# A change to a kernel

A Trainium2 kernel in raw Bass. Each change is traced through the code before it is run; then its result is given, and at the end why.

## The inputs

From the reference program:

~~~python
D_MODEL = 1024
BATCH = 1
SEQ = 512
DEPTH = 1
D_MIX = D_MODEL
D_RG = D_MIX // 2
D_SC = D_MIX - D_RG
RG_HEADS = 8
RG_HEAD_DIM = D_RG // RG_HEADS
RG_CONV = 4
RG_C = 8.0
SC_GROUPS = 8
SC_CONV = 3
D_IN_PROJ = 2 * D_RG + 3 * D_SC
N_GROUPS = 4
EXPERTS_PER_GROUP = 8
N_EXPERTS = N_GROUPS * EXPERTS_PER_GROUP
TOP_K = 2
D_EXPERT = D_MODEL // 4
LN_EPS = 1e-5
DEEPNORM_ALPHA = (2 * DEPTH) ** 0.25
DEEPNORM_BETA = (8 * DEPTH) ** -0.25
kernel_name = "hymba_rglru_shortconv_hmoe_deepnorm"
_drawn_inputs = setup_inputs
def setup_inputs(seed: int = 0) -> dict:
    key = jax.random.key(seed)
    ks = jax.random.split(key, 24)
    f32 = jnp.float32
    nrm = lambda k, shape, scale: jax.random.normal(k, shape, f32) * scale
    x = jax.random.normal(ks[0], (BATCH, SEQ, D_MODEL), f32)
    w_in = nrm(ks[1], (D_MODEL, D_IN_PROJ), D_MODEL ** -0.5)
    rg_conv_w = nrm(ks[2], (RG_CONV, D_RG), RG_CONV ** -0.5)
    rg_conv_b = nrm(ks[3], (D_RG,), 0.02)
    rg_gate_a_w = nrm(ks[4], (RG_HEADS, RG_HEAD_DIM, RG_HEAD_DIM), RG_HEAD_DIM ** -0.5)
    rg_gate_a_b = nrm(ks[5], (D_RG,), 0.02)
    rg_gate_x_w = nrm(ks[6], (RG_HEADS, RG_HEAD_DIM, RG_HEAD_DIM), RG_HEAD_DIM ** -0.5)
    rg_gate_x_b = nrm(ks[7], (D_RG,), 0.02)
    u = jax.random.uniform(ks[8], (D_RG,), f32, 0.9, 0.999)
    sq = u ** (1.0 / RG_C)
    rg_lambda = jnp.log(sq) - jnp.log1p(-sq)
    sc_conv_w = nrm(ks[9], (SC_CONV, D_SC), SC_CONV ** -0.5)
    w_out = nrm(ks[10], (D_MIX, D_MODEL), D_MIX ** -0.5) * DEEPNORM_BETA
    ln1_g = 1.0 + nrm(ks[11], (D_MODEL,), 0.02)
    ln1_b = nrm(ks[12], (D_MODEL,), 0.02)
    router_group_w = nrm(ks[13], (D_MODEL, N_GROUPS), D_MODEL ** -0.5)
    router_group_b = nrm(ks[14], (N_GROUPS,), 0.01)
    router_expert_w = nrm(ks[15], (D_MODEL, N_EXPERTS), D_MODEL ** -0.5)
    router_expert_b = nrm(ks[16], (N_EXPERTS,), 0.01)
    exp_w_gate = nrm(ks[17], (N_EXPERTS, D_MODEL, D_EXPERT), D_MODEL ** -0.5)
    exp_w_up = nrm(ks[18], (N_EXPERTS, D_MODEL, D_EXPERT), D_MODEL ** -0.5)
    exp_w_down = nrm(ks[19], (N_EXPERTS, D_EXPERT, D_MODEL), D_EXPERT ** -0.5) * DEEPNORM_BETA
    ln2_g = 1.0 + nrm(ks[20], (D_MODEL,), 0.02)
    ln2_b = nrm(ks[21], (D_MODEL,), 0.02)
    return {"x": x, "w_in": w_in, "rg_conv_w": rg_conv_w, "rg_conv_b": rg_conv_b,
            "rg_gate_a_w": rg_gate_a_w, "rg_gate_a_b": rg_gate_a_b,
            "rg_gate_x_w": rg_gate_x_w, "rg_gate_x_b": rg_gate_x_b,
            "rg_lambda": rg_lambda, "sc_conv_w": sc_conv_w, "w_out": w_out,
            "ln1_g": ln1_g, "ln1_b": ln1_b,
            "router_group_w": router_group_w, "router_group_b": router_group_b,
            "router_expert_w": router_expert_w, "router_expert_b": router_expert_b,
            "exp_w_gate": exp_w_gate, "exp_w_up": exp_w_up, "exp_w_down": exp_w_down,
            "ln2_g": ln2_g, "ln2_b": ln2_b}
def setup_inputs(seed=0):
    import zlib
    import numpy as np
    out = dict(_drawn_inputs(seed))
    spreads = {}
    factors = {'rg_gate_a_b': 36.758,
     'rg_gate_x_b': 35.302,
     'router_group_b': 18.269,
     'router_expert_b': 8.0,
     'ln2_g': 8.72,
     'ln2_b': 8.116}
    for name, (base, spread) in spreads.items():
        noise = np.random.default_rng([zlib.crc32(name.encode()), seed]).standard_normal(out[name].shape)
        drawn = base * np.exp(spread * noise) if base else spread * noise
        out[name] = __import__('jax').numpy.asarray(drawn.astype(out[name].dtype))
    for name, factor in factors.items():
        out[name] = (out[name] * factor).astype(out[name].dtype)
    return out
~~~

## The kernel

This version passes the check below. Parts that the changes do not touch are left out, as marked.

~~~python
from contextlib import ExitStack
import concourse.bass as bass
from concourse import mybir
F32 = mybir.dt.float32
F32R = mybir.dt.float32r
BF16 = mybir.dt.bfloat16
F16 = mybir.dt.float16
U32 = mybir.dt.uint32
I32 = mybir.dt.int32
ALU = mybir.AluOpType
ACT = mybir.ActivationFunctionType
AX = mybir.AxisListType.X
P = 128
BLOCK = 64
LAID = 6
RING = LAID + 2
ROWS = 8
TOP_K = 2
RG_C = 8.0
LN_EPS = 1e-5
ALPHA = 2.0 ** 0.25
# ... lines 22 to 25 left out
WARM_UP_COUNTS = 30
WARM_UP_FIRST = 8
LOG_TERMS = 9
# ... lines 29 to 34 stand in the diff
    rg_lambda, sc_conv_w, w_out, ln1_g, ln1_b, router_group_w, router_group_b,
    router_expert_w, router_expert_b, exp_w_gate, exp_w_up, exp_w_down, ln2_g, ln2_b, out,
):
    _, T, D = x.shape
    RG_TAPS, D_RG = rg_conv_w.shape
    SC_TAPS, D_SC = sc_conv_w.shape
    N_GROUPS = router_group_w.shape[1]
    N_EXP, _, F = exp_w_gate.shape
    PER_GROUP = N_EXP // N_GROUPS
    NR = N_GROUPS + N_EXP
    TT = T // P
    KT = D // P
    CT = D_RG // P
    H = D // 2
    CHUNK = 2048
    WCOLS = CHUNK // KT
    N_IN = 5 * D_RG // WCOLS
    N_OUT = D * D // P // CHUNK
    N_CHUNKS = N_IN + N_OUT
    HL = 3
    PER_BLOCK = D_RG // WCOLS
    MAX_OVER = TOP_K * T // BLOCK
    ITEMS = N_EXP + MAX_OVER
# ... lines 58 to 60 left out
    with ExitStack() as ctx:
        base = -(-nc.sbuf_base // 64) * 64
        place = [base]
        def at(name, shape, dt, offset):
            return nc.alloc_sbuf_tensor_at(name, shape, dt, offset=offset)
# ... lines 66 to 72 left out
        ident = sb("ident", [P, P])
        tri_place = place[0]
        tri = sb("tri", [P, P], BF16)
        ones_place = place[0]
# ... lines 77 to 96 left out
        chosen_b = sb("chosen_b", [P, TT, N_EXP], BF16)
# ... lines 98 to 110 left out
        gexp = sb("gexp", [P, TT, N_GROUPS])
        gsum = sb("gsum", [P, TT])
        ptop = sb("ptop", [P, TT])
        vdiff = sb("vdiff", [P, TT])
        vexp = sb("vexp", [P, TT])
        wsum = sb("wsum", [P, TT])
        weight = sb("weight", [P, TOP_K, TT])
        iota_f = sb("iota_f", [P, 140])
        down4, up_slot_e = iota_f[:, 0:N_GROUPS], iota_f[:, 4:4 + N_EXP]
        up_slot = iota_f[:, 36:36 + BLOCK]
        x_place = iota_f[:, 100:100 + TOP_K * TT]
        y_place = iota_f[:, 108:108 + TOP_K * TT]
        half_no_row = iota_f[:, 116:117]
        up_block = iota_f[:, 120:120 + 1 + MAX_OVER]
# ... lines 125 to 131 stand in the diff
        ln_b = sb("ln_b", [P, D])
        wgu_first = at("wgu_first", [P, 2, KT, F], F32, first_place)
        wdn_first = at("wdn_first", [P, 2, D], F32, first_place + 16384)
        shared = place[0]
        xTg = [sb(f"xTg{b}", [P, 4, P]) for b in range(2)]
        hid = [sb(f"hid{b}", [P, F]) for b in range(2)]
        hidT = [sb(f"hidT{b}", [P, 2, BLOCK]) for b in range(2)]
        xg_route = [sb(f"xg{b}", [P, H]) for b in (6, 7)]
# ... lines 140 to 143 left out
        x_rows = sb("x_rows", [P, ITEMS], U32)
        y_rows = sb("y_rows", [P, ITEMS], U32)
        slot_weight = sb("slot_weight", [P, ITEMS])
# ... lines 147 to 152 left out
        ring = place[0]
        SLOT = 24576
        wgu = [at(f"wgu{s}", [P, 2, KT, F], F32, ring + s * SLOT) for s in range(LAID)]
        wdn = [at(f"wdn{s}", [P, 2, D], F32, ring + s * SLOT + 16384) for s in range(LAID)]
        spare = ring + LAID * SLOT
# ... lines 158 to 163 left out
        xg = [xg_0, xg_1, xg_2, xg_3, xg_4, xg_5, *xg_route]
# ... lines 165 to 204 left out
        par_rows = at("par_rows", [PARAMS, D_RG], F32, shared)
        iota_i = at("iota_i", [P, 148], I32, y_base + 4096)
        tanh3 = at("tanh3", [P, T], F32, y_base + 2048)
# ... lines 208 to 229 stand in the diff
        over_y_hot = at("over_y_hot", [P, NP, MAX_OVER], F16, route + 2816)
        hot_first = at("hot_first", [P, TT, BLOCK], F32, route + 2048)
        over_slot = at("over_slot", [P, NP, BLOCK], F16, wr_place)
        over_slot_b = over_slot[:, :, :].bitcast(BF16)
# ... lines 234 to 240 stand in the diff
        def sem(name):
            return ctx.enter_context(nc.semaphore(name))
# ... lines 243 to 251 left out
        dn_in = [sem(f"dn_in{s}") for s in range(RING)]
# ... lines 253 to 293 left out
        logits_summed = sem("logits_summed")
        chosen_ready = sem("chosen_ready")
        counted = sem("counted")
# ... lines 297 to 305 left out
        rows_ready = sem("rows_ready")
        gdiff_ready = sem("gdiff_ready")
        gexp_ready = sem("gexp_ready")
        dve = sem("dve_chain")
        act_chain = sem("act_chain")
        xg_zero = sem("xg_zero")
        x_gathered = [sem(f"x_gathered{b}") for b in range(ROWS)]
        y_scattered = [sem(f"y_scattered{b}") for b in range(ROWS)]
# ... lines 314 to 316 left out
        xTg_ready = sem("xTg_ready")
# ... lines 318 to 322 left out
        dn_summed = sem("dn_summed")
        y_copied = sem("y_copied")
# ... lines 325 to 330 stand in the diff
        last_hot_turned = sem("last_hot_turned")
        last_hotT_ready = sem("last_hotT_ready")
        last_y_copied = sem("last_y_copied")
        last_half_added = sem("last_half_added")
        z_summed = sem("z_summed")
# ... lines 336 to 345 left out
        row = lambda v: v.rearrange("(a n) -> a n", a=1)
# ... lines 347 to 360 left out
        def static(i):
            return isinstance(i, int)
        def dealt(rows, a):
            return rows[:, :].rearrange("p (m a j) -> p a m j", a=2, j=4)[:, a, :, :]
        def in_order(rows, h):
            return rows.rearrange("p (a m j) -> p m a j", a=2, j=4)[:, h * H // 8:(h + 1) * H // 8]
        def part_of(rows, a):
            return rows.rearrange("p (m a j) -> p a m j", a=2, j=4)[:, a]
# ... lines 369 to 399 left out
        def mains(b):
            return 16 * len(range(b, N_EXP, ROWS))
# ... lines 402 to 408 left out
        def _(sp_):
            def load_x(q):
                cols = slice(q * D // PIECES, (q + 1) * D // PIECES)
                sp_.dma_start(xres[:, :, cols], x_rows_dram[:, cols].rearrange("(t p) d -> p t d", p=P)).then_inc(x_in[q], 16)
            def load_first(q):
                ks = slice(q * KT // PIECES, (q + 1) * KT // PIECES)
                sp_.dma_start(raw[0][:, :].rearrange("p (k n) -> p k n", k=KT)[:, ks, :], w_in_chunk(0)[:, ks, :]).then_inc(raw_first[q], 16)
            def load_dn(e, s, done):
                sp_.dma_start(wdn[s][:, :, :].rearrange("p j d -> p (j d)"), dn_of(e)).then_inc(done, 16)
# ... lines 418 to 420 left out
            for c in range(1, N_CHUNKS):
                if c >= 2:
                    sp_.wait_ge(w_hi_ready, c - 1)
                    sp_.wait_ge(w_lo_ready, c - 1)
                k = KT if c < N_IN else KT // 2
                sp_.dma_start(raw[c % 2][:, :].rearrange("p (k n) -> p k n", k=k),
                              w_in_chunk(c) if c < N_IN else w_out_chunk(c)).then_inc(raw_in[c % 2], 16)
            def load_gu(e, s, done):
                sp_.dma_start(gu_place(s, 0), gu_of(exp_w_gate, e)).then_inc(done, 16)
                sp_.dma_start(gu_place(s, 1), gu_of(exp_w_up, e)).then_inc(done, 16)
# ... lines 431 to 437 stand in the diff
                load_dn(s, s, dn_in[s])
            first, second = (3 + c % HL for c in (N_IN, N_IN + 1))
            last, = {3, 4, 5} - {first, second}
            chunks_used(sp_, N_IN + 1)
            load_gu(first, first, gu_in[first])
            chunks_used(sp_, N_IN + 2)
            load_gu(second, second, gu_in[second])
            for t in range(Y3):
                sp_.wait_ge(mixed, TT + t + 1)
                load_dn(3 + t, 3 + t, dn_in[3 + t])
            sp_.wait_ge(mixed, 2 * TT)
            load_gu(last, last, gu_in[last])
            load_gu(LAID, LAID, gu_in[LAID])
            sp_.wait_ge(h1_ready, 2 * TT)
            load_dn(LAID, LAID, dn_in[LAID])
            sp_.wait_ge(h1_stored, 16 * TT)
            sp_.wait_ge(first_summed, 2)
            load_gu(LAID + 1, LAID + 1, gu_in[LAID + 1])
            def refill_gu(q):
                sp_.wait_ge(gu_summed, q - RING + 1)
                load_gu(q, slot_of(q), gu_in[slot_of(q)])
            def refill_dn(q):
                sp_.wait_ge(dn_summed, q - RING + 1)
                load_dn(q, slot_of(q), dn_in[slot_of(q)])
# ... lines 462 to 467 stand in the diff
            refill_dn(N_EXP - 2)
            sp_.wait_ge(gu_summed, LAST - RING + 1)
            for half, done in ((0, gu_in[slot_of(LAST)]), (1, last_gu_in)):
                ks = slice(half * KT // 2, (half + 1) * KT // 2)
                for which, w in enumerate((exp_w_gate, exp_w_up)):
                    src = w[LAST:LAST + 1].rearrange("a (p k) f -> p (a k) f", p=P)[:, ks, :]
                    sp_.dma_start(wgu[slot_of(LAST)][:, which, ks, :], src).then_inc(done, 16)
            refill_dn(LAST)
            def load_over(j):
                e = sp_.value_load(over_exp_i[0:1, bass.ds(j, 1)], min_val=0, max_val=N_EXP - 1)
                sp_.wait_ge(dn_summed, j + N_EXP)
                load_gu(e, 0, gu_in[0])
                load_dn(e, 0, dn_in[0])
            overflow(sp_, load_over)
            n = sp_.value_load(n_over[0:1, 0:1], min_val=0, max_val=MAX_OVER)
            sp_.wait_ge(y_scattered[0], 16 * n + mains(0))
# ... lines 484 to 490 stand in the diff
                sp_.dma_start(pair_y[u][:, :], src.rearrange("(p a) h -> p (a h)", a=2)).then_inc(pairs_in[u], 16)
            for t in range(TT - 1):
                sp_.wait_ge(out_ready_pool, t + 1)
                sp_.wait_ge(out_ready, t + 1)
                sp_.dma_start(out_rows[t * P:(t + 1) * P, :], pair_y[2 * t + 1][:, :]).then_inc(out_stored, 16)
            for h in range(2):
                sp_.wait_ge(out_ready, TT + h)
                cols = slice(h * H, (h + 1) * H)
                sp_.dma_start(out_rows[(TT - 1) * P:, cols], pair_y[2 * TT - 1][:, cols]).then_inc(out_stored, 16)
            sp_.wait_ge(out_stored, 16 * (TT + 1))
        @block.gpsimd
        def _(pool):
            pool.memset(ident[:, :], 0.0).then_inc(ident_done, 1)
# ... lines 504 to 532 left out
            pool.tensor_copy(iota_f[BLOCK:, 108:116], iota_i[BLOCK:, 140:148]).then_inc(const_done, 1)
# ... lines 534 to 539 left out
            pool.dma_start(ln_g[:, :], row(ln1_g).to_broadcast([P, D])).then_inc(ln1_in, 16)
            pool.dma_start(ln_b[:, :], row(ln1_b).to_broadcast([P, D])).then_inc(ln1_in, 16)
# ... lines 542 to 546 left out
            pool.dma_start(rbias[:, 0:N_GROUPS], row(router_group_b).to_broadcast([P, N_GROUPS])).then_inc(router_in, 16)
            pool.dma_start(rbias[:, N_GROUPS:NR], row(router_expert_b).to_broadcast([P, N_EXP])).then_inc(router_in, 16)
            pool.wait_ge(y_ready, CT)
            for j in range(CT):
                pool.memset(sc_pad[j][:, 0:SC_TAPS - 1], 0.0).then_inc(pads_zero, 1)
# ... lines 552 to 561 stand in the diff
                pool.indirect_dma_start(out=xg[b][:, :], out_offset=None, in_=h1_rows,
                                        in_offset=bass.IndirectOffsetOnAxis(ap=rows, axis=0),
                                        bounds_check=2 * T - 1, oob_is_err=False).then_inc(x_gathered[b], 16)
            def scatter(b, rows):
                pool.indirect_dma_start(out=y_pairs, out_offset=bass.IndirectOffsetOnAxis(ap=rows, axis=0),
                                        in_=xg[b][:, :], in_offset=None,
# ... lines 568 to 584 stand in the diff
                if done >= 0 and new < N_EXP:
                    pool.wait_ge(y_scattered[done % ROWS], 16 * (done // ROWS + 1))
                    gather(new % ROWS, x_rows[:, new:new + 1])
            def over_rows(j):
# ... lines 589 to 591 left out
                pool.tensor_copy(x_row_now[:, :], x_rows[:, bass.ds(i, 1)]).then_inc(pool_chain, 1)
                pool.tensor_copy(y_row_now[:, :], y_rows[:, bass.ds(i, 1)]).then_inc(pool_chain, 1)
                pool.wait_ge(pool_chain, n + 4)
                pool.wait_ge(y_scattered[0], 16 * j + mains(0))
# ... lines 596 to 602 stand in the diff
                pool.wait_ge(pool_chain, n + 6)
            overflow(pool, over_rows)
            pool.wait_ge(ln2_in, 32)
            for t in range(TT - 1):
                z = pair_y[2 * t + 1][:, 0:H]
                pool.wait_ge(normed2, t + 1)
                pool.tensor_tensor(z, z, ln2g[:, 0:H], ALU.mult).then_inc(out_scaled, 1)
                pool.wait_ge(out_scaled, t + 1)
                pool.tensor_tensor(z, z, ln2b[:, 0:H], ALU.add).then_inc(out_ready_pool, 1)
        @block.scalar
        def _(act):
# ... lines 614 to 618 left out
            def split_hi_first(q):
                act.wait_ge(raw_first[q], 16)
                act.activation(first_cols(w_hi[0], q), first_cols(raw[0], q), ACT.Copy).then_inc(w_hi_first if q < PIECES - 1 else w_hi_ready, 1)
# ... lines 622 to 684 left out
            def copy_h1T(t):
                for n in range(2):
                    act.wait_ge(h1_turned, 2 * t + n + 1)
                    if t >= 2:
                        act.wait_ge(logits_summed, t - 1)
                    act.activation(h1T[t % 2][:, 4 * n:4 * n + 4, :], psum[4 + 2 * (t % 2) + n][:, :], ACT.Copy).then_inc(h1T_ready, 1)
# ... lines 691 to 697 left out
            act.activation(gexp[:, :, :], gexp[:, :, :], ACT.Exp).then_inc(gexp_ready, 1)
            act.activation(vexp[:, :], vdiff[:, :], ACT.Exp).then_inc(gexp_ready, 1)
            def gate(i, b, lag):
# ... lines 701 to 717 stand in the diff
                act.activation(rstd[:, t:t + 1], rstd[:, t:t + 1], ACT.Sqrt).then_inc(dev2_ready, 1)
                if t < TT - 1:
                    act.wait_ge(moments2_ready, t + 1)
                    act.activation(pair_y[2 * t + 1][:, 0:H], z_of(t, 0), ACT.Identity,
                                   bias=shift[:, t:t + 1], scale=rstd[:, t:t + 1]).then_inc(normed2, 1)
        @block.tensor
        def _(pe):
# ... lines 725 to 885 left out
            def turn_first(n):
                pe.wait_ge(first_copied, n + 1)
                for j in (2 * n, 2 * n + 1):
                    rows = xg[0][:, :].rearrange("p (m j) -> p j m", j=4)[:, j, :]
# ... lines 890 to 894 left out
            def turn_x(i, b, g, lag, filled, count):
                pe.wait_ge(filled, count)
                wait_free(pe, xTg_ready, i, lag)
                for j in range(4):
                    rows = xg[g][:, :].rearrange("p (m j) -> p j m", j=4)[:, j, :]
                    mm = pe.transpose(psum[b][:, j * P:(j + 1) * P], rows, ident[:, :])
                mm.then_inc(xg_turned, 1)
            def gate_up(i, s, b, lag, loads, late=None):
                pe.wait_ge(gu_in[s], 32 * loads)
                pe.wait_ge(xTg_ready, i + 1)
                wait_free(pe, hid_ready, i, lag)
                for k in range(KT):
                    h, j = divmod(k, 4)
                    if late is not None and k == KT // 2:
                        pe.wait_ge(late, 32)
                    for which in range(2):
                        mm = pe.matmul(psum[2 + b][BLOCK * which:BLOCK * which + BLOCK, 0:F],
                                       xTg[b][:, j, h * BLOCK:(h + 1) * BLOCK], wgu[s][:, which, k, :],
                                       start=k == 0, stop=k == KT - 1)
                mm.then_inc(gu_summed, 1)
# ... lines 915 to 922 left out
            def turn_hid(i, b, lag):
                pe.wait_ge(hid_ready, i + 1)
                wait_free(pe, hidT_ready, i, lag)
                for j in range(2):
                    cols = hid[b][:, :].rearrange("p (m j) -> p j m", j=2)[:, j, :]
                    mm = pe.transpose(psum[4 + b][:, j * P:(j + 1) * P], cols, ident[:, :])
                mm.then_inc(hid_turned, 1)
            def down(i, s, b, lag, loads):
                pe.wait_ge(dn_in[s], 16 * loads)
                pe.wait_ge(hidT_ready, i + 1)
                wait_free(pe, y_copied, i, lag)
                for j in range(2):
                    for n in range(2):
# ... lines 936 to 941 stand in the diff
                down(q + r * RING, slot_of(q), q % 2, 2, loads_of(q, r))
            def pe_item(q, r):
                if q > 2 and (not static(r) or q + 1 < N_EXP):
# ... lines 945 to 956 stand in the diff
                    pe.wait_ge(first_xT_half, 1)
                    gate_up_first((0,))
                    turn_first(1).then_inc(xg_turned, 1)
                    gate_up_first((1,))
                    pe.wait_ge(xTg_ready, 1)
                    gate_up_first((2, 3)).then_inc(gu_summed, 1)
                    pe.wait_ge(hot_ready, 3)
                    sum_rows(7, 0, hot_slot, hot_y).then_inc(table_summed, 1)
# ... lines 965 to 973 left out
                if q == 2:
# ... lines 975 to 979 left out
                    sum_weights(3, 2 * MAX_OVER, hot_slot_b, hot_w)
                    sum_weights(3, 2 * MAX_OVER + N_EXP, over_slot_b, over_w).then_inc(over_summed, 1)
# ... lines 982 to 1025 stand in the diff
            chain = [0]
            def link(ins):
                chain[0] += 1
                ins.then_inc(dve, 1)
                v.wait_ge(dve, chain[0])
            def split_lo(c):
                v.wait_ge(w_hi_ready, c + 1)
                v.tensor_tensor(w_lo[c][:, :], raw[c % 2][:, :], w_hi[c][:, :], ALU.subtract).then_inc(w_lo_ready, 1)
            def step(ins):
                chain[0] += 1
                ins.then_inc(dve, 1)
            def before_last():
                v.wait_ge(dve, chain[0] - 1)
            def split_lo_first(q):
# ... lines 1040 to 1044 left out
                v.tensor_tensor(w_lo[0][:, cols], raw[0][:, cols], w_hi[0][:, cols], ALU.subtract).then_inc(w_lo_first if q < PIECES - 1 else w_lo_ready, 1)
# ... lines 1046 to 1070 left out
            def taps(dst, src, j, first, n, bias, done=None):
# ... lines 1072 to 1076 left out
                for i in range(n - 1):
                    ins = v.scalar_tensor_tensor(out=dst, in0=src(i), scalar=w(i), in1=dst, op0=ALU.mult, op1=ALU.add)
# ... lines 1079 to 1224 left out
            v.tensor_tensor(chosen_b[:, :, :], chosen[:, 0, :, :], chosen[:, 1, :, :], ALU.add).then_inc(chosen_ready, 1)
            v.tensor_tensor(gexp[:, :, :], g_logits, gmax[:, :].unsqueeze(2).to_broadcast([P, TT, N_GROUPS]), ALU.subtract).then_inc(gdiff_ready, 1)
            v.tensor_tensor(vdiff[:, :], top8[:, :, 1], top8[:, :, 0], ALU.subtract).then_inc(gdiff_ready, 1)
            pairs = lambda ap: ap.rearrange("p k t e -> p (k t) e")
            per_pair = lambda ap, n: ap.unsqueeze(2).to_broadcast([P, NP, n])
            v.tensor_tensor(hot_x[:, :, :], pairs(chosen[:, :, :, :]), per_pair(x_place, N_EXP), ALU.mult).then_inc(hot_ready, 1)
            v.wait_ge(counted, 1)
            counts = psum[0][:, 0:TT * N_EXP].rearrange("p (t e) -> p t e", t=TT).unsqueeze(1).to_broadcast([P, TOP_K, TT, N_EXP])
            totals = psum[0][:, TT * N_EXP:(TT + 1) * N_EXP]
            for t in range(TT):
                v.scalar_tensor_tensor(out=hot_first[:, t, :], in0=up_slot, scalar=psum[0][:, t * N_EXP:t * N_EXP + 1],
                                       in1=chosen_b[:, t, 0:1].to_broadcast([P, BLOCK]), op0=ALU.is_equal, op1=ALU.mult).then_inc(first_hot, 1)
            link(v.tensor_tensor(prod[:, :, :, :], counts, chosen[:, :, :, :], ALU.mult))
# ... lines 1238 to 1245 stand in the diff
                v.tensor_copy(xTg[b][:, :, :], psum[b][:, :].rearrange("p (j m) -> p j m", j=4)).then_inc(xTg_ready, 1)
            down_half = (BLOCK - 1) / (2.0 * BLOCK)
            step(v.tensor_scalar(extra[:, :], totals, 1.0 / BLOCK, -1.0 / BLOCK - down_half, ALU.mult, ALU.add))
            step(v.tensor_scalar(blk[:, :], rank[:, :], 1.0 / BLOCK, -down_half, ALU.mult, ALU.add))
            before_last()
            step(v.tensor_scalar(extra[:, :], extra[:, :], RNE, -RNE, ALU.add, ALU.add))
            before_last()
            step(v.tensor_scalar(blk[:, :], blk[:, :], RNE, -RNE, ALU.add, ALU.add))
            def copy_first(n):
                v.wait_ge(first_summed, n + 1)
                v.tensor_copy(halves_of(xg[0][:, :], n), psum[4 + n][:, 0:F].rearrange("p (m j) -> p m j", j=2)).then_inc(first_copied, 1)
            def copy_first_T(n, done):
                v.tensor_copy(xTg[0][:, 2 * n:2 * n + 2, :],
                              psum[0][:, 2 * n * P:2 * (n + 1) * P].rearrange("p (j m) -> p j m", j=2)).then_inc(done, 1)
            v.wait_ge(table_summed, 1)
            v.tensor_scalar(x_rows[:, 0:N_EXP], psum[1][:, 0:N_EXP], half_no_row, None, ALU.add).then_inc(rows_ready, 1)
# ... lines 1262 to 1278 left out
            v.tensor_scalar(y_rows[:, 0:N_EXP], psum[7][:, 0:N_EXP], half_no_row, None, ALU.add).then_inc(rows_ready, 1)
# ... lines 1280 to 1285 left out
            def find_over():
                link(v.tensor_copy(n_over[:, :], extra_sum[0:1, N_EXP - 1:N_EXP]))
                link(v.tensor_tensor(over_cmp[:, :, :], extra_sum[0:1, :].unsqueeze(1).to_broadcast([1, MAX_OVER, N_EXP]),
                                     up_block[0:1, 0:MAX_OVER].unsqueeze(2).to_broadcast([1, MAX_OVER, N_EXP]), ALU.is_le))
                link(v.tensor_reduce(over_exp[:, :], over_cmp[:, :, :], AX, ALU.add))
                link(v.tensor_copy(over_exp_i[:, :], over_exp[:, :]))
            def take_over():
# ... lines 1293 to 1312 stand in the diff
                weighted(hot_w, pairs(chosen[:, :, :, :]), N_EXP).then_inc(hot_w_ready, 1)
                weighted(over_w, over_match[:, :, :], MAX_OVER).then_inc(hot_w_ready, 1)
            def take_slot_weights():
                v.wait_ge(over_summed, 1)
                v.tensor_copy(slot_weight[:, :], psum[3][:, 2 * MAX_OVER:2 * MAX_OVER + ITEMS]).then_inc(slot_weight_ready, 1)
# ... lines 1318 to 1326 stand in the diff
                v.tensor_tensor(hid[b][0:BLOCK, :], hid[b][BLOCK:, :], psum[2 + b][BLOCK:2 * BLOCK, 0:F], ALU.mult).then_inc(hid_ready, 1)
            def copy_hidT(i, b, lag):
                v.wait_ge(hid_turned, i + 1)
                wait_free(v, dn_summed, i, lag)
                v.tensor_copy(hidT[b][:, :, :], psum[4 + b][:, 0:2 * P].rearrange("p (j m) -> p j m", j=2)[:, :, 0:BLOCK]).then_inc(hidT_ready, 1)
            def add_y(i, g, b):
                v.wait_ge(dn_summed, i + 1)
                col = slot_weight[:, i:i + 1] if static(i) else slot_weight[:, bass.ds(i, 1)]
                v.scalar_tensor_tensor(out=xg[g][:, :], in0=psum[6 + b][:, :], scalar=col, in1=xg[g][:, :],
                                       op0=ALU.mult, op1=ALU.add).then_inc(y_copied, 1)
            def add_main_y(q, r):
                add_y(q + r * RING, q % ROWS, q % 2)
            def dve_item(q, r):
                i = q + r * RING
                if q == 0:
# ... lines 1342 to 1349 stand in the diff
                    match_over()
                    return
                if q == 2:
                    take_over()
                    take_slot_weights()
# ... lines 1355 to 1362 stand in the diff
                copy_hidT(i, q % 2, 2)
# ... lines 1364 to 1373 stand in the diff
                for h in range(2):
                    v.wait_ge(z_summed, 2 * t + h + 1)
                    step(v.bn_stats(stats[:, t, h, :], z_of(t, h)))
                v.wait_ge(dve, chain[0])
                link(v.bn_aggr(moments[:, t, :], stats[:, t, :, :]))
                v.tensor_scalar(rstd[:, t:t + 1], moments[:, t, 1:2], LN_EPS * 4.0 / ALPHA ** 2, None, ALU.add).then_inc(var2_ready, 1)
# ... lines 1380 to 1387 left out
                for h in halves:
                    cols = slice(h * H, (h + 1) * H)
                    v.scalar_tensor_tensor(out=pair_y[2 * t + 1][:, cols], in0=z_of(t, h), scalar=rstd[:, t:t + 1], in1=ln2b[:, cols],
                                           op0=ALU.mult, op1=ALU.add).then_inc(out_ready, 1)
# ... lines 1392 to 1410 left out
~~~

## The check

Each version is built for the chip and then run in the instruction-level simulator with its race detector on. The run must end, and the outputs must be finite and agree with the reference within bounds. A version can fail by a data race, a semaphore race, a deadlock, NaN or inf, wrong values, a read of memory that it has not written, or a refusal by the build. The simulator fills memory that was never written with NaN and refuses most reads of bytes that still belong to an earlier tile. The race detector takes semaphore waits and drains, with what follows from them, as order. Queue order serves between TensorE's matmuls and transposes, except in the row-tile case below; on another engine it does not order a compute instruction's write after an earlier compute instruction's read, whatever the distance. It also counts as data races, when nothing orders them, two engines on one PSUM bank and 32-partition quadrant, reads included; two matmuls from different row tiles of one tiling mode into one bank and quadrant; and two Pool instructions in which different Q7 cores both read or both write the same 16 partitions, the cores being counted from each operand's start partition. A wait on an engine's compute instruction covers its earlier compute instructions. Most reads of SBUF or PSUM bytes last written under another tensor's name are refused, padding included.

## Change 1, to the kernel above

~~~diff
--- before.py
+++ after.py
@@ -29,6 +29,7 @@
 PIECES = 4
 PARTS = 3
 HOT = 2.0 ** -7
+DIRECT = (30, 31)
 LAST = 31
 def hybrid_moe_layer(
     nc, x, w_in, rg_conv_w, rg_conv_b, rg_gate_a_w, rg_gate_a_b, rg_gate_x_w, rg_gate_x_b,
@@ -125,7 +126,8 @@
         fold = at("fold", [P, BLOCK], F32, tri_place)
         w_parts = at("w_parts", [P, PARTS, TOP_K * TT], BF16, ones_place)
         w_rest = at("w_rest", [P, TOP_K * TT], F32, ones_place + 64)
-        last_rank = at("last_rank", [P, TT], F32, ones_place + 96)
+        last_rank = at("last_rank", [P, 2, TT], F32, ones_place + 96)
+        gpair = at("gpair", [P, TT, 2], F32, ones_place + 160)
         first_place = place[0]
         xres = sb("xres", [P, TT, D])
         ln_g = sb("ln_g", [P, D])
@@ -208,22 +210,23 @@
         wg = at("wg", [P, CT, 2, 64], F32, shared_y + 4096)
         bias_across = at("bias_across", [P, CT, PARAMS], F32, shared_y + 6144)
         th = [tanhs[:, j, :] for j in range(3)] + [tanh3[:, :]]
-        last_hot = at("last_hot", [P, TT, 2, BLOCK], F32, ring + SLOT)
-        last_hotT = at("last_hotT", [P, TT, P], F32, ring + SLOT + 2048)
-        last_y = at("last_y", [P, H], F32, ring + SLOT + 4096)
+        last_hot = [at(f"last_hot{n}", [P, TT, 2, BLOCK], F32, ring + SLOT + 6144 * n) for n in range(2)]
+        last_hotT = [at(f"last_hotT{n}", [P, TT, P], F32, ring + SLOT + 6144 * n + 2048) for n in range(2)]
+        last_y = [at(f"last_y{n}", [P, H], F32, ring + SLOT + 6144 * n + 4096) for n in range(2)]
         ln2g = at("ln2g", [P, D], F32, ring + SLOT + 16384)
         ln2b = at("ln2b", [P, D], F32, ring + SLOT + 20480)
         pair_y = [at(f"pair_y{u}", [P, D], F32, ring + 2 * SLOT + 4096 * u) for u in range(2 * TT)]
         NP = TOP_K * TT
-        route = shared + 7168
+        table = spare + 16384
+        route = table + 4096
         chosen = at("chosen", [P, TOP_K, TT, N_EXP], F32, route)
         prod = at("prod", [P, TOP_K, TT, N_EXP], F32, route + 1024)
         masked = at("masked", [P, TT, N_EXP], F32, route + 2048)
-        hot_slot = at("hot_slot", [P, NP, BLOCK], F16, spare + 24576)
-        hot_x = at("hot_x", [P, NP, N_EXP], F16, spare + 25600)
-        hot_y = at("hot_y", [P, NP, N_EXP], F16, spare + 26112)
+        hot_slot = at("hot_slot", [P, NP, BLOCK], F16, table)
+        hot_x = at("hot_x", [P, NP, N_EXP], F16, table + 1024)
+        hot_y = at("hot_y", [P, NP, N_EXP], F16, table + 1536)
         hot_slot_b = hot_slot[:, :, :].bitcast(BF16)
-        hot_w = at("hot_w", [P, PARTS, NP, N_EXP], BF16, spare + 26624)
+        hot_w = at("hot_w", [P, PARTS, NP, N_EXP], BF16, table + 2048)
         over_w = at("over_w", [P, PARTS, NP, MAX_OVER], BF16, route + 1024)
         over_match = at("over_match", [P, NP, MAX_OVER], F32, route + 2048)
         over_x_hot = at("over_x_hot", [P, NP, MAX_OVER], F16, route + 2560)
@@ -234,7 +237,7 @@
         over_cmp = at("over_cmp", [1, MAX_OVER, N_EXP], F16, route + 3072)
         assert wr_place + NP * BLOCK * 2 <= wr_place + KT * NR * 4
         def z_of(t, h):
-            return psum[2 * t + h][:, :]
+            return psum[((0, 2), (4, 6), (1, 3), (5, 7))[t][h]][:, :]
         h1_rows = nc.dram_tensor("h1_rows", (2 * T, H), F32, kind="Internal").ap()
         y_pairs = nc.dram_tensor("y_pairs", (2 * TOP_K * T, H), F32, kind="Internal").ap()
         psum = [ctx.enter_context(nc.psum_tensor(f"bank{b}", [P, 512], F32)) for b in range(8)]
@@ -325,6 +328,10 @@
         pool_chain = sem("pool_chain")
         pairs_in = [sem(f"pairs_in{u}") for u in range(2 * TT)]
         hot_w_ready = sem("hot_w_ready")
+        parts_ready = sem("parts_ready")
+        wsum_ready = sem("wsum_ready")
+        w_inverse = sem("w_inverse")
+        pool_w = sem("pool_w")
         slot_weight_ready = sem("slot_weight_ready")
         fold_ready = sem("fold_ready")
         last_hot_ready = sem("last_hot_ready")
@@ -431,7 +438,6 @@
             chunks_used(sp_, N_IN)
             load_gu(0, 0, gu_in[0])
             load_dn(0, 0, dn_in[0])
-            load_dn(LAID + 1, LAID + 1, dn_in[LAID + 1])
             sp_.wait_ge(y_lo_ready, KT)
             for s in range(1, 3):
                 load_gu(s, s, gu_in[s])
@@ -462,6 +468,8 @@
             refill_gu(RING)
             refill_dn(RING)
             refill_gu(RING + 1)
+            sp_.wait_ge(rows_ready, 4)
+            load_dn(LAID + 1, LAID + 1, dn_in[LAID + 1])
             for q in range(RING + 1, N_EXP - 2):
                 refill_gu(q + 1)
                 refill_dn(q)
@@ -484,7 +492,7 @@
             for b in range(1, ROWS):
                 sp_.wait_ge(y_scattered[b], mains(b))
             for u in range(2 * TT):
-                if u == 4:
+                if u == 2:
                     sp_.dma_start(ln2g[:, :], row(ln2_g).to_broadcast([P, D])).then_inc(ln2_in, 16)
                     sp_.dma_start(ln2b[:, :], row(ln2_b).to_broadcast([P, D])).then_inc(ln2_in, 16)
                 src = y_pairs[2 * u * P:2 * (u + 1) * P, :]
@@ -552,10 +560,27 @@
             for t in range(TT):
                 if t == TT - 1:
                     pool.wait_ge(mixed, 2 * TT)
-                    pool.memset(xg[3][:, :], 0.0).then_inc(xg_zero, 1)
+                    for b in (3, 7):
+                        pool.memset(xg[b][:, :], 0.0).then_inc(xg_zero, 1)
                 pool.wait_ge(h1_ready, 2 * t + 2)
                 pool.dma_start(h1_rows[2 * t * P:2 * (t + 1) * P, :].rearrange("(p a) h -> p (a h)", a=2), xres[:, t, :]).then_inc(h1_stored, 16)
-            pool.wait_ge(xg_zero, 3)
+            for b in (4, 5):
+                pool.memset(xg[b][:, :], 0.0).then_inc(xg_zero, 1)
+            pool.wait_ge(logits_summed, TT)
+            pool.memset(xg[6][:, :], 0.0).then_inc(xg_zero, 1)
+            pool_links = [0]
+            def pool_link(ins):
+                pool_links[0] += 1
+                ins.then_inc(pool_w, 1)
+                pool.wait_ge(pool_w, pool_links[0])
+            w = weight[:, :, :].rearrange("p k t -> p (k t)")
+            pool.wait_ge(counted, 1)
+            pool.wait_ge(gexp_ready, 2)
+            pool_link(pool.tensor_tensor(gpair[:, :, :], gexp[:, :, 0:2], gexp[:, :, 2:4], ALU.add))
+            pool_link(pool.tensor_tensor(gsum[:, :], gpair[:, :, 0], gpair[:, :, 1], ALU.add))
+            pool_link(pool.tensor_tensor(wsum[:, :], vexp[:, :], gsum[:, :], ALU.mult))
+            pool.tensor_tensor(wsum[:, :], wsum[:, :], gsum[:, :], ALU.add).then_inc(wsum_ready, 1)
+            pool.wait_ge(xg_zero, ROWS - 1)
             pool.wait_ge(h1_stored, 16 * TT)
             pool.wait_ge(rows_ready, 1)
             def gather(b, rows):
@@ -568,17 +593,23 @@
                                         bounds_check=2 * TOP_K * T - 1, oob_is_err=False).then_inc(y_scattered[b], 16)
             for i in range(1, 4):
                 gather(i, x_rows[:, i:i + 1])
-            pool.wait_ge(rows_ready, 4)
-            for b in range(4, ROWS):
-                pool.memset(xg[b][:, :], 0.0).then_inc(xg_zero, 1)
-            for b in range(4, ROWS):
-                pool.wait_ge(xg_zero, b)
-                gather(b, x_rows[:, b:b + 1])
+            pool.wait_ge(w_inverse, 1)
+            pool_link(pool.tensor_scalar(weight[:, 0, :], weight[:, 0, :], 2.0 / (ALPHA * HOT), None, ALU.mult))
+            pool_link(pool.tensor_tensor(weight[:, 1, :], weight[:, 0, :], vexp[:, :], ALU.mult))
+            pool_link(pool.tensor_copy(w_parts[:, 0, :], w))
+            pool_link(pool.tensor_tensor(w_rest[:, :], w, w_parts[:, 0, :], ALU.subtract))
+            pool_link(pool.tensor_copy(w_parts[:, 1, :], w_rest[:, :]))
+            pool_link(pool.tensor_tensor(w_rest[:, :], w_rest[:, :], w_parts[:, 1, :], ALU.subtract))
+            pool.tensor_copy(w_parts[:, 2, :], w_rest[:, :]).then_inc(parts_ready, 1)
+            for i in range(4, ROWS):
+                gather(i, x_rows[:, i:i + 1])
+            pool.wait_ge(rows_ready, 2)
             GATHER_LAG = 2
-            for i in range(N_EXP - 1):
-                if i == LAST - 3:
-                    pool.wait_ge(x_gathered[LAST % ROWS], mains(LAST % ROWS))
-                    scatter(LAST % ROWS, y_rows[:, LAST:LAST + 1])
+            for i in range(N_EXP - 2):
+                if i in (LAST - 4, LAST - 3):
+                    e = DIRECT[i - LAST + 4]
+                    pool.wait_ge(x_gathered[e % ROWS], mains(e % ROWS))
+                    scatter(e % ROWS, y_rows[:, e:e + 1])
                 pool.wait_ge(y_copied, i + 1)
                 scatter(i % ROWS, y_rows[:, i:i + 1])
                 done, new = i - GATHER_LAG, i - GATHER_LAG + ROWS
@@ -596,7 +627,7 @@
                 pool.tensor_tensor(held[:, :], held[:, :], held[:, :], ALU.mult).then_inc(pool_chain, 1)
                 gather(0, x_row_now[:, :])
                 pool.wait_ge(pool_chain, n + 5)
-                pool.wait_ge(y_copied, i)
+                pool.wait_ge(y_copied, i - 1)
                 pool.tensor_tensor(held[:, :], held[:, :], held[:, :], ALU.mult).then_inc(pool_chain, 1)
                 scatter(0, y_row_now[:, :])
                 pool.wait_ge(y_scattered[0], 16 * j + 16 + mains(0))
@@ -701,17 +732,22 @@
                 act.wait_ge(gu_summed, i + 1)
                 wait_free(act, hid_turned, i, lag)
                 act.activation(hid[b][BLOCK:, :], psum[2 + b][0:BLOCK, 0:F], ACT.Silu).then_inc(gated_ready, 1)
+            def copy_last(n):
+                i = DIRECT[n]
+                act.wait_ge(dn_summed, i + 1)
+                act.activation(last_y[n][:, :], psum[6 + i % 2][:, :], ACT.Copy, scale=slot_weight[:, i:i + 1]).then_inc(last_y_copied, 1)
             def act_item(q, r):
                 if static(r) and q == LAST:
-                    act.wait_ge(last_hot_turned, 1)
-                    act.activation(last_hotT[:, :, :], psum[0][:, :].rearrange("p (t n) -> p t n", t=TT), ACT.Copy).then_inc(last_hotT_ready, 1)
+                    act.wait_ge(slot_weight_ready, 1)
+                    for n in range(2):
+                        act.wait_ge(last_hot_turned, n + 1)
+                        act.activation(last_hotT[n][:, :, :], psum[n][:, :].rearrange("p (t n) -> p t n", t=TT), ACT.Copy).then_inc(last_hotT_ready, 1)
+                    copy_last(0)
                 gate(q + r * RING, q % 2, 2)
             rounds(act, act_item)
-            act.wait_ge(dn_summed, LAST + 1)
-            act.wait_ge(slot_weight_ready, 1)
-            act.activation(last_y[:, :], psum[6 + LAST % 2][:, :], ACT.Copy, scale=slot_weight[:, LAST:LAST + 1]).then_inc(last_y_copied, 1)
+            copy_last(1)
             def act_over(j):
-                gate(j + N_EXP, 0, 1)
+                gate(j + N_EXP, 1, 1)
             overflow(act, act_over)
             for t in range(TT):
                 act.wait_ge(var2_ready, t + 1)
@@ -936,6 +972,20 @@
                         mm = pe.matmul(psum[6 + b][BLOCK * n:BLOCK * n + BLOCK, :], hidT[b][:, j, :],
                                        part_of(wdn[s][:, j, :], n), start=j == 0, stop=j == 1)
                 mm.then_inc(dn_summed, 1)
+            halves_added = [0]
+            halves_of_tile = {}
+            def add_last(n, t, turn, first, done=None):
+                was, count = halves_of_tile.get(t, (turn, 0))
+                if was != turn:
+                    pe.wait_ge(last_half_added, count)
+                for h in range(2):
+                    a = h ^ turn
+                    rows = slice(BLOCK * a, BLOCK * (a + 1))
+                    pe.matmul(part_of(z_of(t, h), a), last_hotT[n][rows, t, :], last_y[n][rows, h * F:(h + 1) * F],
+                              start=first and turn == 0, stop=done is not None).then_inc(last_half_added if done is None else done, 1)
+                if done is None:
+                    halves_added[0] += 2
+                    halves_of_tile[t] = turn, halves_added[0]
             def turn_main_x(q, r):
                 turn_x(q + r * RING, q % 2, q % ROWS, 2, x_gathered[q % ROWS], gathered(q, r))
             def main_down(q, r):
@@ -945,12 +995,20 @@
                     turn_main_x(q + 1, r)
                 if static(r) and q == LAST:
                     main_down(q - 1, r)
-                    pe.wait_ge(last_hot_ready, 1)
-                    for t in range(TT):
-                        mm = pe.transpose(psum[0][:, t * P:(t + 1) * P], last_hot[:, t, :, :].rearrange("p a n -> p (a n)"), ident[:, :])
-                    mm.then_inc(last_hot_turned, 1)
+                    pe.wait_ge(xTg_ready, LAST + 1)
+                    for n in range(2):
+                        pe.wait_ge(last_hot_ready, n + 1)
+                        for t in range(TT):
+                            mm = pe.transpose(psum[n][:, t * P:(t + 1) * P], last_hot[n][:, t, :, :].rearrange("p a n -> p (a n)"), ident[:, :])
+                        mm.then_inc(last_hot_turned, 1)
                     gate_up(q, slot_of(q), q % 2, 2, loads_of(q, r), last_gu_in)
+                    pe.wait_ge(last_hotT_ready, 2)
+                    pe.wait_ge(last_y_copied, 1)
+                    add_last(0, 0, 0, True)
+                    add_last(0, 1, 0, True)
                     turn_hid(q, q % 2, 2)
+                    add_last(0, 0, 1, True)
+                    add_last(0, 1, 1, True)
                     return
                 if q == 0:
                     pe.wait_ge(gu_in[0], 32)
@@ -982,44 +1040,45 @@
                 main_down(q - 1, r)
                 turn_hid(q + r * RING, q % 2, 2)
             rounds(pe, pe_item)
-            pe.wait_ge(last_hotT_ready, 1)
             main_down(N_EXP - 1, 0)
             def pe_over(j):
                 i = j + N_EXP
                 loads = j + 1 + sum(slot_of(q) == 0 for q in range(N_EXP))
-                turn_x(i, 0, 0, 1, x_gathered[0], 16 * j + mains(0))
-                gate_up(i, 0, 0, 1, loads)
-                turn_hid(i, 0, 1)
-                down(i, 0, 0, 2, loads)
+                turn_x(i, 1, 0, 1, x_gathered[0], 16 * j + mains(0))
+                gate_up(i, 0, 1, 1, loads)
+                turn_hid(i, 1, 1)
+                pe.wait_ge(last_y_copied, 2)
+                down(i, 0, 1, 3, loads)
             overflow(pe, pe_over)
             n = pe.value_load(n_over[0:1, 0:1], min_val=0, max_val=MAX_OVER)
-            pe.wait_ge(y_copied, n + N_EXP - 1)
+            pe.wait_ge(y_copied, n + N_EXP - 2)
             pe.wait_ge(fold_ready, 1)
-            def add_pairs(t):
+            def add_pairs(t, first):
                 for u in (2 * t, 2 * t + 1):
                     pe.wait_ge(pairs_in[u], 16)
                 for h in range(2):
                     for q in range(2):
-                        pe.matmul(z_of(t, h)[BLOCK * q:BLOCK * (q + 1), :], fold[:, :], in_order(pair_y[2 * t + q][:, :], h), start=True, stop=False)
-            def add_last(t, turn):
-                if turn == 1:
-                    pe.wait_ge(last_half_added, 2 * t + 2)
-                for h in range(2):
-                    a = h ^ turn
-                    rows = slice(BLOCK * a, BLOCK * (a + 1))
-                    pe.matmul(part_of(z_of(t, h), a), last_hotT[rows, t, :], last_y[rows, h * F:(h + 1) * F],
-                              start=False, stop=turn == 1).then_inc(z_summed if turn else last_half_added, 1)
-            add_pairs(0)
-            add_pairs(1)
-            pe.wait_ge(last_y_copied, 1)
-            add_last(0, 0)
-            add_last(1, 0)
-            add_last(0, 1)
-            add_last(1, 1)
-            for t in range(2, TT):
-                add_pairs(t)
-                add_last(t, 0)
-                add_last(t, 1)
+                        mm = pe.matmul(z_of(t, h)[BLOCK * q:BLOCK * (q + 1), :], fold[:, :], in_order(pair_y[2 * t + q][:, :], h),
+                                       start=first, stop=t > 0)
+                    if t > 0:
+                        mm.then_inc(z_summed, 1)
+            add_pairs(0, False)
+            pe.wait_ge(last_y_copied, 2)
+            add_last(1, 0, 0, False)
+            add_last(1, 1, 0, False)
+            add_last(1, 0, 1, False, z_summed)
+            add_last(1, 1, 1, False)
+            add_last(0, 2, 0, True)
+            add_last(1, 2, 0, False)
+            add_pairs(1, False)
+            add_last(0, 2, 1, True)
+            add_last(1, 2, 1, False)
+            add_last(0, 3, 0, True)
+            add_pairs(2, False)
+            add_last(1, 3, 0, False)
+            add_last(0, 3, 1, True)
+            add_last(1, 3, 1, False)
+            add_pairs(3, False)
         @block.vector
         def _(dve_):
             v = dve_
@@ -1238,8 +1297,11 @@
             link(v.tensor_reduce(rank[:, :], pairs(prod[:, :, :, :]), AX, ALU.add))
             v.tensor_tensor(hot_slot[:, :, :], up_slot.unsqueeze(1).to_broadcast([P, NP, BLOCK]), per_pair(rank[:, :], BLOCK), ALU.is_equal).then_inc(hot_ready, 1)
             v.tensor_tensor(hot_y[:, :, :], pairs(chosen[:, :, :, :]), per_pair(y_place, N_EXP), ALU.mult).then_inc(hot_ready, 1)
-            step(v.scalar_tensor_tensor(out=last_rank[:, :], in0=psum[0][:, 0:TT * N_EXP].rearrange("p (t e) -> p t e", t=TT)[:, :, LAST], scalar=1.0,
-                                        in1=chosen_b[:, :, LAST], op0=ALU.add, op1=ALU.mult))
+            per_expert = psum[0][:, 0:TT * N_EXP].rearrange("p (t e) -> p e t", t=TT)
+            step(v.scalar_tensor_tensor(out=last_rank[:, :, :], in0=per_expert[:, DIRECT[0]:DIRECT[1] + 1, :], scalar=1.0,
+                                        in1=chosen_b[:, :, DIRECT[0]:DIRECT[1] + 1].rearrange("p t e -> p e t"), op0=ALU.add, op1=ALU.mult))
+            v.wait_ge(wsum_ready, 1)
+            v.reciprocal(weight[:, 0, :], wsum[:, :]).then_inc(w_inverse, 1)
             def copy_xT(i, b, lag):
                 v.wait_ge(xg_turned, i + 1)
                 wait_free(v, gu_summed, i, lag)
@@ -1293,20 +1355,8 @@
                 v.wait_ge(over_summed, 1)
                 v.tensor_scalar(x_rows[:, N_EXP:ITEMS], psum[3][:, 0:MAX_OVER], half_no_row, None, ALU.add).then_inc(rows_ready, 1)
                 v.tensor_scalar(y_rows[:, N_EXP:ITEMS], psum[3][:, MAX_OVER:2 * MAX_OVER], half_no_row, None, ALU.add).then_inc(rows_ready, 1)
-            def take_weights():
-                w = weight[:, :, :].rearrange("p k t -> p (k t)")
-                v.wait_ge(gexp_ready, 2)
-                link(v.tensor_reduce(gsum[:, :], gexp[:, :, :], AX, ALU.add))
-                link(v.tensor_scalar(wsum[:, :], vexp[:, :], 1.0, None, ALU.add))
-                link(v.tensor_tensor(wsum[:, :], wsum[:, :], gsum[:, :], ALU.mult))
-                link(v.reciprocal(weight[:, 0, :], wsum[:, :]))
-                link(v.tensor_scalar(weight[:, 0, :], weight[:, 0, :], 2.0 / (ALPHA * HOT), None, ALU.mult))
-                link(v.tensor_tensor(weight[:, 1, :], weight[:, 0, :], vexp[:, :], ALU.mult))
-                link(v.tensor_copy(w_parts[:, 0, :], w))
-                link(v.tensor_tensor(w_rest[:, :], w, w_parts[:, 0, :], ALU.subtract))
-                link(v.tensor_copy(w_parts[:, 1, :], w_rest[:, :]))
-                link(v.tensor_tensor(w_rest[:, :], w_rest[:, :], w_parts[:, 1, :], ALU.subtract))
-                link(v.tensor_copy(w_parts[:, 2, :], w_rest[:, :]))
+            def spread_weights():
+                v.wait_ge(parts_ready, 1)
                 def weighted(out, hots, n):
                     return v.tensor_tensor(out[:, :, :, :], hots.unsqueeze(1).to_broadcast([P, PARTS, NP, n]),
                                            w_parts[:, :, :].unsqueeze(3).to_broadcast([P, PARTS, NP, n]), ALU.mult)
@@ -1318,9 +1368,10 @@
                 v.tensor_tensor(fold[:, :], ident[:, 0:BLOCK], ident[:, BLOCK:P], ALU.add).then_inc(fold_ready, 1)
                 v.wait_ge(slot_weight_ready, 1)
             def find_last():
-                link(v.tensor_scalar(last_rank[:, :], last_rank[:, :], -1.0, None, ALU.add))
-                v.tensor_tensor(last_hot[:, :, :, :], up_slot.unsqueeze(1).unsqueeze(1).to_broadcast([P, TT, 2, BLOCK]),
-                                last_rank[:, :].unsqueeze(2).unsqueeze(3).to_broadcast([P, TT, 2, BLOCK]), ALU.is_equal).then_inc(last_hot_ready, 1)
+                link(v.tensor_scalar(last_rank[:, :, :], last_rank[:, :, :], -1.0, None, ALU.add))
+                for n in range(2):
+                    v.tensor_tensor(last_hot[n][:, :, :, :], up_slot.unsqueeze(1).unsqueeze(1).to_broadcast([P, TT, 2, BLOCK]),
+                                    last_rank[:, n, :].unsqueeze(2).unsqueeze(3).to_broadcast([P, TT, 2, BLOCK]), ALU.is_equal).then_inc(last_hot_ready, 1)
             def make_hid(i, b, lag):
                 v.wait_ge(gated_ready, i + 1)
                 wait_free(v, hid_turned, i, lag)
@@ -1342,8 +1393,9 @@
                     make_hid(0, 0, 2)
                     copy_hidT(0, 0, 2)
                 if q == 1:
+                    spread_weights()
+                if q == 2:
                     find_over()
-                    take_weights()
                 if not static(r) or q + 1 < N_EXP:
                     copy_xT(i + 1, (q + 1) % 2, 2)
                 if q == 0:
@@ -1355,8 +1407,6 @@
                     add_main_y(0, 0)
                 if static(r) and q == LAST - 2:
                     find_last()
-                if static(r) and q == LAST:
-                    add_main_y(q - 1, r)
                 make_hid(i, q % 2, 2)
                 if q > 1 and not (static(r) and q == LAST):
                     add_main_y(q - 1, r)
@@ -1364,10 +1414,10 @@
             rounds(v, dve_item)
             def dve_over(j):
                 i = j + N_EXP
-                copy_xT(i, 0, 1)
-                make_hid(i, 0, 1)
-                copy_hidT(i, 0, 1)
-                add_y(i, 0, 0)
+                copy_xT(i, 1, 1)
+                make_hid(i, 1, 1)
+                copy_hidT(i, 1, 1)
+                add_y(i, 0, 1)
             overflow(v, dve_over)
             v.wait_ge(ln2_in, 32)
             for t in range(TT):
~~~

### Trace

1. Hunks in order.
- `DIRECT = (30, 31)`. `last_rank` grows to [P,2,TT], and `gpair` is new in the bytes of `ones`.
- `last_hot`, `last_hotT` and `last_y` become pairs in slot 1. The hot tables move to `spare+16384` and `route` to 4096 bytes above it. `z_of` gets a new bank map.
- Four semaphores are new. SP loads `wdn[7]` later, and ln2 at `u == 2`.
- Pool zeroes xg 4..7 earlier and computes the weights. Its scatter loop ends at 29, and scatters 30 and 31 are issued directly.
- ACT gets `copy_last`. PE gets a new `add_last`, partly inside item 31. Overflow uses parity 1.
- DVE changes `last_rank` and the reciprocal, moves `find_over` to q=2, and drops add_y(30).

2. Space. `table` holds hot_slot 1024, hot_x 512, hot_y 512 and hot_w 3·8·32·2 = 1536 bytes, so it ends at 3584 of 4096. `route` ends with over_cmp at 3072+1024 = 4096. Together they take 8192 bytes, one `wdn` slot. The placement of slots 6 and 7 is left out. The printed evidence is that only `load_dn(7)` moved, to after `rows_ready` 4. Its old place overwrote the slot well before routing, so earlier contents were dead by then. In the bytes of `ones`, w_parts is 0..48, w_rest 64..96, last_rank 96..128 and gpair 160..192, of 256. They do not overlap.

3. Does the `wdn[7]` DMA overwrite a table still in use? The fourth `rows_ready` comes in `take_over`, after `over_summed`, which covers the PE's reads of hot_w and over_w. `find_over` is linked and precedes `take_over` at q=2. All uses are behind the wait. For deadlock: SP has passed gu_summed 2 and dn_summed 1 by then, and q=2 does not use slot 7. No cycle arises.

4. Early memsets. shared+7168 follows xTg (4096), hid (2048) and hidT (1024), so xg[6] is at the old `route` and xg[7] at shared+9216. The old tables are gone from there. xg[6] waits `logits_summed` TT, xg[7] waits `mixed`, and xg[4] and xg[5] follow `h1_ready`. The previous tenants are in left-out lines, so this stays only partly checked. The count is 2 earlier memsets, 3 and 7, 4 and 5, then 6: seven, equal to ROWS-1.

5. Pool weights. Pool waits `counted` before writing gpair over `ones`, and `gexp_ready` 2 before gexp and vexp. Every dependent pair is linked through `pool_w`. Algebra: vexp·gsum + gsum = (1+vexp)·gsum, as before. DVE waits `wsum_ready`, writes weight[:,0,:], and Pool waits `w_inverse`. Is there a cycle? Pool's wsum needs nothing later from DVE; `rows_ready` 1 is awaited after wsum is issued, and DVE reaches it after the reciprocal. Pool then needs only `w_inverse` for w_parts, and DVE takes `parts_ready` at q=1. All operands are SBUF, so Pool may access them, and each core stays on its own partitions.

6. Scatter loop. Gather 30 is issued at i=24 after y_scattered[6] for item 22, and gather 31 at i=25. The direct scatters come at i=27 and 28 and wait x_gathered 64. DVE no longer writes xg for item 30, so only reads coincide. `y_copied` totals 30: q=30 adds item 29, and nothing adds 30 or 31. The loop's last wait is 30. Overflow j waits i-1 = 31+j, which is 30 plus j+1 adds. PE's final wait is n+30.

7. down() waits. down(31) with lag 2 needs 30, which is item 29's read of bank 7. Overflow with lag 3 needs 30+j: for j=0 bank 7 was read by ACT, covered by `last_y_copied` 2; for j=1, 31 covers the first overflow add. The counts hold.

8. Item 31 order. PE runs down(30), waits xTg_ready 32 (bank 1 free), transposes into banks 0 and 1, then gate_up into bank 3. ACT copies both hotT, waits dn_summed 31, copies bank 6, then gates item 31. PE waits hotT 2 and last_y 1, both issued by ACT before its gate. DVE's make_hid follows the gate, and turn_hid follows it. No deadlock.

9. Bank conflicts of the early sums: z(0) is banks 0 and 2, z(1) is 4 and 6. Bank 0 was read by the hotT copy, waited. Bank 2's readers for item 30 are covered by hid_ready before turn_hid(30), bank 4's by hidT_ready before down(30), and bank 6's by last_y 1. Overflow uses only 1, 3, 5 and 7, so the partial sums survive. z(2) and z(3) use those odd banks after `y_copied` and last_y 2.

10. Written bits. Turn 0 with start clears a whole bank and writes one column half; turn 1 without start finds the other half's bits clear and overwrites. This is the rule the Trainium skill's page "PSUM — Partial Sum Buffer" gives for `first_mm`. For t=0 and t=1, n=0 writes both halves early, and everything later adds. For t=2: n=0 turn 0 starts, n=1 turn 0 adds, n=0 turn 1 overwrites its half, n=1 turn 1 adds, then add_pairs. For t=3, the same. No later start clears an open bank.

11. Row tiles. Turns swap rows 0..63 and 64..127 in one bank. The counts run: early t0 2, t1 4; turn 1 waits 2 then 4, ending at 6 and 8. Late t0 turn 0 waits 6 (to 10), t1 waits 8 (to 12), t0 turn 1 waits 10 and increments z_summed, t1 turn 1 waits 12 (to 14). t2: 16, 18, then a wait of 18; t3: 24, 26, then a wait of 26. Every swap waits the latest half of its tile. add_pairs uses all rows, another mode. z_summed goes 2, 4, 6, 8 in tile order, each after that tile's last term.

12. Slot 1 reuse. The pairs of buffers take 12288 of the 16384 gate-up bytes. Item 25 is its last user; find_last at q=29 follows copy_xT(30), which waits on gu_summed past 25. The ln2 loads follow all the scatters, and thus item 25's down. `last_rank` is linked before use, and its PSUM source has bank 0 unwritten until DVE's later copies.

13. Moving `find_over` leaves n_over ready before rows_ready 3 and 4. Pool dropped its wait for 4 but reaches overflow only after y_copied 30, later on DVE.

14. The riskiest new access is the early accumulation into banks 0, 2, 4 and 6, closed by `last_hotT_ready` 2 and `last_y_copied` 1 with overflow on odd banks. What remains is left-out placement, where the printed offsets agree. The forecast is that the version passes.

Verdict before the run: it passes the check (chance of passing: 84 in 100).

### Result

The version passed the check.

## Why change 1 passed

A near version failed with a data race:

~~~text
PsumBankConflict: PSUM bank conflict (core 0): PE WRITE(bank1) and the earlier PE WRITE(bank1) both use PSUM bank 1, partitions 0-31, and nothing orders them: the earlier instruction is PE instruction #1925 and engine PE is only synchronized with PE instructions through #1924. PSUM collision: two Tensor Engine matmuls from different row tiles (stationary operands at SBUF partitions 0 and 64, tiling mode 64x128) write the same PSUM bank quadrant (partitions 0-127 and 0-127) without ordering. The PE array runs different row tiles of one tiling mode concurrently; on trn2 this is NRT error 1004 (PSUM_COLLISION) at 4 or more fp32 columns per matmul and silently wrong sums at 1-2 columns.
[cut]
~~~

From that version to this one:

~~~diff
--- before.py
+++ after.py
@@ -973,20 +973,18 @@
                                        part_of(wdn[s][:, j, :], n), start=j == 0, stop=j == 1)
                 mm.then_inc(dn_summed, 1)
-            half_added = {}
             halves_added = [0]
+            halves_of_tile = {}
             def add_last(n, t, turn, first, done=None):
-                if turn == 1 and (0, t) in half_added:
-                    pe.wait_ge(last_half_added, half_added[n, t])
+                was, count = halves_of_tile.get(t, (turn, 0))
+                if was != turn:
+                    pe.wait_ge(last_half_added, count)
                 for h in range(2):
                     a = h ^ turn
                     rows = slice(BLOCK * a, BLOCK * (a + 1))
-                    mm = pe.matmul(part_of(z_of(t, h), a), last_hotT[n][rows, t, :], last_y[n][rows, h * F:(h + 1) * F], start=first and turn == 0, stop=done is not None)
-                    if done is not None:
-                        mm.then_inc(done, 1)
-                    elif turn == 0:
-                        mm.then_inc(last_half_added, 1)
-                if turn == 0:
+                    pe.matmul(part_of(z_of(t, h), a), last_hotT[n][rows, t, :], last_y[n][rows, h * F:(h + 1) * F],
+                              start=first and turn == 0, stop=done is not None).then_inc(last_half_added if done is None else done, 1)
+                if done is None:
                     halves_added[0] += 2
-                    half_added[n, t] = halves_added[0]
+                    halves_of_tile[t] = turn, halves_added[0]
             def turn_main_x(q, r):
                 turn_x(q + r * RING, q % 2, q % ROWS, 2, x_gathered[q % ROWS], gathered(q, r))
~~~

The easiest place to break is the swap of row tiles inside one PSUM bank. In `add_last`, `a = h ^ turn` picks `last_hotT[n][rows, t, :]` from partitions 0 to 63 or 64 to 127, and both turns write the bank of `z_of(t, h)`. The message states the rule: matmuls from different row tiles of one tiling mode must be ordered in a bank quadrant. The PSUM skill page agrees.

For t=2 the calls run n=0 turn 0, n=1 turn 0, `add_pairs(1)`, then n=0 turn 1. The near version waited at turn 1 for `half_added[n, t]`, the count of n=0 alone, which is 10 there, since only turn 0 raised the semaphore. The n=1 turn 0 matmuls, which raise it to 12, stayed uncovered. That fits bank 1 (`z_of(2, 0)`), stationary partitions 0 and 64, and PE synchronized through #1924 with #1925 outstanding. The earlier matmul is likely the h=0 one of `add_last(1, 2, 0, False)`, and the later one the h=0 one of `add_last(0, 2, 1, True)`.

This version keeps, per tile, the latest turn and count in `halves_of_tile[t] = turn, halves_added[0]`. It waits whenever `was != turn`, so n=0 turn 1 waits for 18. It also covers a swap from turn 1 back to turn 0, as in `add_last(1, 0, 0, False)`, which waits for 6.

On a chip. No chip run of this version is shown, and a pass in the simulator leaves that open.

The trace in hindsight. Step 11 decided it: the swap for t=2 waits for 18 and that for t=3 for 26, and both recount correctly. Step 14 called another access the riskiest, the early sums in banks 0, 2, 4 and 6, though the near run failed on the swap that step 11 had closed.



Steps 2, 3 and 4 rested on left-out placement of slots 6 and 7 and of earlier tenants. The size "256" of `ones` in step 2 is not printed either. The pass settles these doubts for the simulator: the table space, the earlier memsets and the later load of `wdn[7]` are all accepted.

To carry over. When accumulations from several sources into one PSUM bank quadrant are interleaved over two row tiles of one tiling mode, check that at each change of row tile a wait or an explicit drain covers the last matmul of the other tile into that bank, whichever source issued it, in both directions.
